# A change to a kernel

A Trainium2 kernel in Tile. Each change is traced through the code before it is run; then its result is given, and at the end why.

## The inputs

From the reference program:

~~~python
D_MODEL = 1024
BATCH = 1
SEQ = 1024
DEPTH = 1
CHUNK = 64
P_DIM = 256
SB_HEAD_DIM = 64
SB_WIDTH = 3 * D_MODEL // 8
SB_HEADS = SB_WIDTH // SB_HEAD_DIM
SB_QBLOCK = 128
ML_HEADS = 4
ML_WIDTH = 3 * D_MODEL // 8
ML_HEAD_DIM = ML_WIDTH // ML_HEADS
CONV_K = 4
SGU_WIDTH = D_MODEL - SB_WIDTH - ML_WIDTH
SGU_GROUPS = 4
SGU_GROUP_DIM = SGU_WIDTH // SGU_GROUPS
SGU_BLOCK = 128
IN_SPLITS = (SB_WIDTH, SB_WIDTH, SB_WIDTH, ML_WIDTH, ML_WIDTH, ML_WIDTH, ML_WIDTH, ML_HEADS, ML_HEADS, SGU_WIDTH, SGU_WIDTH)
N_IN = 3 * SB_WIDTH + 4 * ML_WIDTH + 2 * ML_HEADS + 2 * SGU_WIDTH
N_GROUPS = 4
EXPERTS_PER_GROUP = 8
N_EXPERTS = N_GROUPS * EXPERTS_PER_GROUP
TOP_K = 2
D_EXPERT = D_MODEL // 4
MOE_BLOCK = 512
EPS = 1e-6
kernel_name = "hymba_style_sb_mlstm_gmlp_hmoe_ple"
F32 = jnp.float32
~~~

The reference program's inputs, by name, type and shape:

~~~text
x: float32 [1, 1024, 1024]
p: float32 [1, 1, 1024, 256]
norm1_g: float32 [1, 1024]
w_in: float32 [1, 1024, 3208]
conv_w: float32 [1, 4, 768]
conv_b: float32 [1, 768]
igate_b: float32 [1, 4]
fgate_b: float32 [1, 4]
mnorm_g: float32 [1, 384]
sb_out_g: float32 [1, 384]
sgu_ln_g: float32 [1, 256]
sgu_ln_b: float32 [1, 256]
sgu_w: float32 [1, 4, 128, 128]
sgu_b: float32 [1, 4, 128]
sgu_out_g: float32 [1, 256]
w_out: float32 [1, 1024, 1024]
norm2_g: float32 [1, 1024]
router_gw: float32 [1, 1024, 4]
router_gb: float32 [1, 4]
router_ew: float32 [1, 1024, 32]
router_eb: float32 [1, 32]
w_gate: float32 [1, 32, 1024, 256]
w_up: float32 [1, 32, 1024, 256]
w_down: float32 [1, 32, 256, 1024]
ple_norm_g: float32 [1, 1024]
ple_gate_w: float32 [1, 1024, 1024]
ple_proj_w: float32 [1, 256, 1024]
final_g: float32 [1024]
~~~

## The kernel

This version passes the check below. Parts that the changes do not touch are left out, as marked.

~~~python
import math
from contextlib import ExitStack
import concourse.bass as bass
import concourse.tile as tile
from concourse import mybir
from concourse.bass import ds
from concourse.masks import make_identity
from concourse._compat import with_exitstack
F32 = mybir.dt.float32
F16 = mybir.dt.float16
I32 = mybir.dt.int32
AF = mybir.ActivationFunctionType
OP = mybir.AluOpType
AX = mybir.AxisListType
PSUM = bass.MemoryType.PSUM
DRAM = bass.MemoryType.DRAM
P = 128
S = 1024
D = 1024
NT = S // P
KT = D // P
EPS = 1e-6
SW = 64.0
ISW = 1.0 / SW
# ... lines 25 to 27 left out
HM = 4
DM = 96
WM = HM * DM
WU = 256
NG = 4
# ... lines 33 to 35 left out
NE = 32
EPG = 8
DE = 256
# ... lines 39 to 41 left out
NB = WM + 8
NWST = 6
FOUR = {mybir.EngineType.PE, mybir.EngineType.Activation, mybir.EngineType.DVE, mybir.EngineType.Pool}
@with_exitstack
def hybrid_kernel(ctx, tc, x, p, norm1_g, w_in, conv_w, conv_b, igate_b, fgate_b, mnorm_g, sb_out_g,
                  sgu_ln_g, sgu_ln_b, sgu_w, sgu_b, sgu_out_g, w_out, norm2_g,
                  router_gw, router_gb, router_ew, router_eb, w_gate, w_up, w_down,
                  ple_norm_g, ple_gate_w, ple_proj_w, final_g, out, dbg=None, stop=99):
    nc = tc.nc
    dbg = dbg or {}
    def pool(c, name, bufs=1, side="left", space=None):
        kw = {"space": space} if space is not None else {"side": side, "reuse_waits": "tile"}
        return c.enter_context(tc.tile_pool(name=name, bufs=bufs, **kw))
    const = pool(ctx, "const")
    dram = pool(ctx, "dram", space=DRAM)
    ps = pool(ctx, "ps", 1, space=PSUM)
    small = pool(ctx, "small", 4)
    jk = const.tile([P, D], F16, name="jk")
    turn = {}
    def bank(which, name, dt=F32, n=512):
        i = turn.get(which, 0)
        turn[which] = i + 1
        b = which[i % len(which)]
        return ps.tile([P, n], dt, tag="b" + b, name=name)
    def tap(name, view, src):
        if name in dbg:
            nc.sync.dma_start(view(dbg[name]), src)
    def rows(src, n):
        return bass.AP(tensor=src.tensor, offset=src.offset, ap=[[0, P], [1, n]])
    def rsq(ms, n, cnt, name, tag):
        a = small.tile([P, n], F32, name=name + "a", tag=tag + "a")
        nc.vector.tensor_scalar(a, ms, 1.0 / cnt, EPS, op0=OP.mult, op1=OP.add)
# ... lines 74 to 76 left out
    def rnorm(src, n, name, tag):
        ms = small.tile([P, 1], F32, name=name, tag=tag + "m")
        nc.scalar.activation(jk[:, :n], src, AF.Square, accum_out=ms)
        return rsq(ms, 1, n, name, tag)
    def split(hi, lo, src, scale):
        nc.scalar.activation(hi, src, AF.Copy, scale=scale)
        nc.vector.scalar_tensor_tensor(lo, src, scale, hi, op0=OP.mult, op1=OP.subtract)
    def mm3(o, a, w, first, last):
        nc.tensor.matmul(o, a[0], w[0], start=first, stop=False)
        nc.tensor.matmul(o, a[0], w[1], start=False, stop=False)
        nc.tensor.matmul(o, a[1], w[0], start=False, stop=last)
    nc.scalar.preload_act_table_set("natural_log_exp_and_others")
    nhalf = const.tile([P, 8], F32, name="nhalf")
    nc.vector.memset(nhalf, -0.5)
    ident = const.tile([P, P], F32, name="ident")
    make_identity(nc, ident)
    identh = const.tile([P, P], F16, name="identh")
    nc.vector.tensor_copy(identh, ident)
    negm = const.tile([P, P], F16, name="negm")
    nc.vector.memset(negm, 0.0)
    nc.gpsimd.affine_select(negm, negm, pattern=[[-1, P]], compare_op=OP.is_gt, fill=-60000.0,
                            base=0, channel_multiplier=1)
    wmask = const.tile([P, P], F32, name="wmask")
    nc.vector.memset(wmask, 0.0)
    nc.gpsimd.affine_select(wmask, wmask, pattern=[[1, P]], compare_op=OP.is_ge, fill=-1e30,
                            base=0, channel_multiplier=-1)
    tri = const.tile([P, P], F16, name="tri")
    nc.vector.memset(tri, 1.0)
    nc.gpsimd.affine_select(tri, tri, pattern=[[1, P]], compare_op=OP.is_gt, fill=0.0,
                            base=0, channel_multiplier=-1)
    ones = const.tile([P, P], F16, name="ones")
    nc.vector.memset(ones, 1.0)
    one1 = const.tile([P, 1], F32, name="one1")
    nc.vector.memset(one1, 1.0)
    gy = const.tile([P, D], F32, name="gy")
    COLS = const.tile([P, 4, NT, HM], F32, name="COLS")
    gates = const.tile([P, 2, NT, HM], F32, name="gates")
    vec = const.tile([P, 64], F32, name="vec")
    zqk = dram.tile([2 * WM, S], F32, name="zqk")
    zvb = dram.tile([S, HM * (DM + 1)], F32, name="zvb")
    zob = dram.tile([S, WM], F32, name="zob")
    zyc = dram.tile([S, WU], F32, name="zyc")
    mxd = dram.tile([NT * HM, P], F32, name="mxd")
# ... lines 120 to 126 stand in the diff
    hp = pool(cL, "hT")
    hTh = hp.tile([P, KT, S], F16, name="hTh")
    hTl = hp.tile([P, KT, S], F16, name="hTl")
    wp = pool(cL, "wp", 2)
    ev = pool(cL, "ev", 2)
    def load_w(name, cols):
        n = sum(c[1] for c in cols)
        wh = wp.tile([P, KT, NB], F16, name=name + "h", tag="wh")
        wl = wp.tile([P, KT, NB], F16, name=name + "l", tag="wl")
        parts = []
        for k0 in range(0, KT, 2):
            st = wp.tile([P, 2, NB], F32, name=f"{name}s{k0}", tag="wst", bufs=3)
            o = 0
            for c0, cn in cols:
                nc.sync.dma_start(st[:, :, o:o + cn],
                                  w_in[0, k0 * P:(k0 + 2) * P, c0:c0 + cn].rearrange("(k q) n -> q k n", q=P))
                o += cn
            parts.append((wh[:, k0:k0 + 2, :n], wl[:, k0:k0 + 2, :n], st[:, :, :n]))
        return wh, wl, parts
    def split_w(W):
        lo = lambda h, l, st: nc.vector.scalar_tensor_tensor(l, st, SW, h, op0=OP.mult, op1=OP.subtract)
        for n, (h, l, st) in enumerate(W[2]):
            if n:
                lo(*W[2][n - 1])
            nc.scalar.activation(h, st, AF.Copy, scale=SW)
            yield
        lo(*W[2][-1])
    def proj(name, m, n, ops, halves=True):
        pz = bank("012", name)
        for k in range(KT):
            a, w = ops(k)
            mm3(pz[:m, :n], a, w, k == 0, k == KT - 1)
            if halves and k == KT // 2 - 1:
                yield None
        yield pz
    def projT(name, W, c0, m, half):
        sl = slice(half * 512, half * 512 + 512)
        return proj(name, m, 512, lambda k: ([w[:, k, c0:c0 + m] for w in W[:2]], (hTh[:, k, sl], hTl[:, k, sl])))
    def projN(name, W, n, t, halves=True):
        sl = slice(t * P, t * P + P)
        return proj(name, P, n, lambda k: ((hTh[:, k, sl], hTl[:, k, sl]), [w[:, k, :n] for w in W[:2]]), halves)
    cR = ExitStack()
    yap = pool(cR, "yap", 1, "right")
    ya = yap.tile([P, NT, WA], F32, name="ya")
    cA = ExitStack()
    vp = pool(cA, "vp", 1, "right")
    V = vp.tile([P, NT, HA, 2, DA], F16, name="V")
    lgb = vp.tile([P, 2, WU], F32, name="lgb")
    swT = vp.tile([P, NG, P], F32, name="swT")
    uv = vp.tile([P, NT, 2, WU], F32, name="uv")
    qkp = pool(cA, "qkp", 2, "right")
    def qk_out(QK, qp, kp, half):
        QH, QL, KS = QK
        A, B = slice(0, 64), slice(64, 128)
        sl = slice(half * 512, half * 512 + 512)
        if qp is not None:
            for q, R in ((0, A), (1, B)):
                nc.scalar.activation(QH[R, q, sl], qp[R], AF.Copy, scale=ISW)
            for q, R in ((0, A), (1, B)):
                nc.vector.scalar_tensor_tensor(QL[R, q, sl], qp[R], ISW, QH[R, q, sl], op0=OP.mult, op1=OP.subtract)
            yield
            for T in (QH, QL):
                nc.sync.dma_start(T[B, 0, sl], T[A, 0, sl])
                nc.sync.dma_start(T[A, 1, sl], T[B, 1, sl])
        else:
            for q, R in ((0, A), (1, B)):
                nc.scalar.activation(KS[R, q, sl], kp[R], AF.Copy, scale=ISW)
            for q, R, O in ((0, A, B), (1, B, A)):
                nc.vector.scalar_tensor_tensor(KS[O, q, sl], kp[R], ISW, KS[R, q, sl],
                                               op0=OP.mult, op1=OP.subtract)
    def proj_qk(j, W, QK, *halves):
        for half in halves:
            yield projT(f"pq{j}{half}", W, 0, P, half), lambda pz: qk_out(QK, pz, None, half)
            yield projT(f"pk{j}{half}", W, P, P, half), lambda pz: qk_out(QK, None, pz, half)
    def qk_tiles(j):
        return [qkp.tile([P, 2, S], F16, name=f"{n}{j}", tag=n) for n in ("QH", "QL", "KS")]
    QKS = [qk_tiles(0)]
    with ExitStack() as cx:
        xp = pool(cx, "xp", 3, "right")
        g1 = xp.tile([P, D], F32, name="g1", bufs=1)
        vrow = xp.tile([64, P], F32, name="vrow", bufs=1)
        nc.vector.memset(vrow, 0.0)
        for t in range(NT):
            sl = slice(t * P, t * P + P)
            xt = xp.tile([P, D], F32, name=f"x{t}", tag="x")
            nc.sync.dma_start(xt, x[0, sl, :])
            if t == 0:
                nc.scalar.dma_start(g1, rows(norm1_g, D))
# ... lines 215 to 221 left out
            r = rnorm(xt, D, f"r1_{t}", "n1")
            nc.vector.scalar_tensor_tensor(xt, xt, r, g1, op0=OP.mult, op1=OP.mult)
            for k0 in (0, 4):
                pt = bank("56", f"pt{t}{k0}")
                for k in range(4):
                    nc.tensor.transpose(pt[:, k * P:(k + 1) * P], xt[:, (k0 + k) * P:(k0 + k + 1) * P], ident)
                split(hTh[:, k0:k0 + 4, sl], hTl[:, k0:k0 + 4, sl], pt.rearrange("p (k t) -> p k t", t=P), 1.0)
            *_, pz = projN(f"pv{t}", WV, WA, t)
            src = pz[:, :WA].rearrange("p (h d) -> p h d", d=DA)
            split(V[:, t, :, 0, :], V[:, t, :, 1, :], src, ISW)
# ... lines 232 to 236 left out
        nc.scalar.dma_start(vrow[8:16], ple_norm_g[0].rearrange("(k c) -> k c", c=P))
# ... lines 238 to 240 left out
        for src, o, n in ((sb_out_g, 0, WA), (mnorm_g, WA, WM), (sgu_out_g, WA + WM, WU)):
            nc.gpsimd.dma_start(gy[:, o:o + n], rows(src, n))
        pv = bank("56", "pvec")
        nc.tensor.transpose(pv[:, :64], vrow, ident[:64, :64])
        nc.vector.tensor_copy(vec, pv[:, :64])
        nc.gpsimd.dma_start(lgb[:, 0], rows(sgu_ln_g, WU))
        nc.gpsimd.dma_start(lgb[:, 1], rows(sgu_ln_b, WU))
        sw = xp.tile([P, NG, P], F32, name="sw", bufs=1)
        nc.sync.dma_start(sw, sgu_w[0].rearrange("g t s -> t g s"))
        nc.vector.memset(sw[0:64, :, 64:128], 0.0)
        pt = bank("56", "psw")
        for g in range(NG):
            nc.tensor.transpose(pt[:, g * P:(g + 1) * P], sw[:, g, :], ident)
        nc.vector.tensor_copy(swT, pt.rearrange("p (g t) -> p g t", t=P))
    at = pool(cA, "at", 2, "right")
    u2 = pool(cA, "u2", 2, "right")
    side = []
    fresh = []
    def advance():
        for g in list(side):
            if next(g, side) is side:
                side.remove(g)
    def sgu(i):
        u, vt = uv[:, i, 0], uv[:, i, 1].rearrange("p (g d) -> p g d", g=NG)
        st = u2.tile([P, NG, 6], F32, name=f"st{i}", tag="st")
        mv = u2.tile([P, NG, 2], F32, name=f"mv{i}", tag="mv")
        for g in range(NG):
            nc.vector.bn_stats(st[:, g], vt[:, g])
            nc.vector.bn_aggr(mv[:, g], st[:, g])
# ... lines 270 to 276 left out
        nc.gpsimd.tensor_tensor(vf, vf, lgb[:, 1], op=OP.add)
        yield
        pm = bank("012", f"pm{i}")
# ... lines 280 to 283 left out
        for g in range(NG):
            gs = slice(g * 64, g * 64 + 64)
            nc.vector.scalar_tensor_tensor(yc[:, gs], pm[:, gs], vec[:, 46 + g:47 + g], u[:, gs],
                                           op0=OP.add, op1=OP.mult)
        yield
        r = rnorm(yc, WU, f"ru{i}", "su")
# ... lines 290 to 292 left out
        tap("y", lambda d: d[i * P:(i + 1) * P, WA + WM:], yc)
    def uv_out(pz, a, t):
        nc.scalar.activation(uv[:, t, a], pz[:, :WU], AF.Copy, scale=ISW)
        yield
        if a and t == NT - 1:
            nc.scalar.activation(uv, uv, AF.Gelu_apprx_tanh)
            nc.scalar.preload_act_table_set("natural_log_exp_and_others")
            side.append(sgu_all())
    def proj_uv(a, W):
        for t in range(NT):
            yield projN(f"puv{a}{t}", W, WU, t, False), lambda pz: uv_out(pz, a, t)
    def sgu_all():
        live = []
        for n in range(2 * NT + 8):
            if n % 2 == 0 and n < 2 * NT:
                live.append(sgu(n // 2))
            for g in list(live):
                if next(g, side) is side:
                    live.remove(g)
            yield
    def ob_out(pz, t):
        zr = ev.tile([P, HM * (DM + 1)], F32, name=f"zob{t}", tag="zr", bufs=3)[:, :WM]
        nc.vector.tensor_scalar(gates[:, :, t], pz[:, WM:WM + 8].rearrange("p (q h) -> p q h", q=2), ISW, None, op0=OP.mult)
        nc.vector.tensor_scalar(zr, pz[:, :WM], -ISW, ZCLAMP, op0=OP.mult, op1=OP.min)
# ... lines 317 to 319 left out
        nc.scalar.activation(zr, zr, AF.Exp, scale=-1.0)
# ... lines 321 to 359 left out
        nc.scalar.activation(sg, sg, AF.Exp, scale=-1.0)
# ... lines 361 to 378 left out
        pt = bank("012", "grt")
# ... lines 380 to 394 left out
        pt = bank("012", "gre")
# ... lines 396 to 398 left out
        be = mi[:, HM + R:2 * R + HM]
# ... lines 400 to 404 left out
        pt = bank("012", "grm")
# ... lines 406 to 416 left out
        nc.scalar.activation(e3, m0, AF.Exp, scale=-1.0, bias=gb[:, 2:3])
        yield
        pt = bank("012", "grc")
# ... lines 420 to 423 left out
    class Step:
        def __init__(self, h, i):
            self.h, self.i, self.n = h, i, (i + 1) * P
# ... lines 427 to 456 left out
        def turned(self):
            h, i = self.h, self.i
            self.t = []
            for s0 in range(0, i + 1, 4):
                m = min(4, i + 1 - s0)
                pt = bank("56", f"at{h}{i}{s0}")
                for b in range(m):
                    nc.tensor.transpose(pt[:, b * P:(b + 1) * P], self.zc[:, (s0 + b) * P:(s0 + b + 1) * P], ident)
                self.t.append((m, pt))
# ... lines 466 to 482 left out
        def finish(self):
            h, i = self.h, self.i
            nc.vector.tensor_reduce(ya[:, i, h * DA:(h + 1) * DA], self.pa.rearrange("p l d -> p d l"),
                                    axis=AX.X, op=OP.add)
            if h == HA - 1:
                side.append(self.norm())
        def norm(self):
            i = self.i
            r = rnorm(ya[:, i], WA, f"ra{i}", "na")
            yield
            nc.vector.scalar_tensor_tensor(ya[:, i], ya[:, i], r, gy[:, 0:WA], op0=OP.mult, op1=OP.mult)
            tap("y", lambda d: d[i * P:(i + 1) * P, 0:WA], ya[:, i])
    def projections():
# ... lines 496 to 507 left out
        def run(groups, first):
            for g, (mms, then) in enumerate(groups):
                for pz in mms:
                    if pz is not None:
                        fresh.append(then(pz))
                    yield
                if g == first:
                    sp.append(split_w(nxt))
                    side.append(sp[0])
            for g in sp:
                for _ in g:
                    pass
            sp.clear()
# ... lines 521 to 527 left out
    with tc.manual_schedule(engines=FOUR):
# ... lines 529 to 563 left out
    wst = pool(ctx, "wst", NWST)
# ... lines 565 to 578 left out
    class Rows:
        def __init__(self, c):
            self.c, self.sl = c, slice(c * P, c * P + P)
        def load_m(self):
            c, sl = self.c, self.sl
# ... lines 584 to 592 left out
        def load_o(self):
            t, sl = self.c, self.sl
            self.yc = o2.tile([P, WU], F32, name=f"ycl{t}", tag="ycl")
            nc.sync.dma_start(self.yc, zyc[sl, :])
            self.xt = o2.tile([P, D], F32, name=f"xr{t}", tag="xr")
            nc.sync.dma_start(self.xt, x[0, sl, :])
        def decay(self):
# ... lines 600 to 619 left out
        def reads(self):
# ... lines 621 to 625 left out
            if c:
# ... lines 627 to 630 left out
                nc.vector.tensor_tensor(nd, nd, v97(pn), op=OP.add)
# ... lines 632 to 640 left out
            tap("hb_raw", lambda d: d[self.sl, :].rearrange("q (h d) -> q h d", d=DM), self.hh)
            self.sq = m2.tile([P, HM, DM], F32, name=f"jkm{c}", tag="jkm")
            nc.gpsimd.tensor_tensor(self.sq, self.hh, self.hh, op=OP.mult)
        def state(self):
            c = self.c
            if c == NT - 1:
                return
            pc = bank("3", f"pcs{c}")
# ... lines 649 to 653 left out
            else:
                for h in range(HM):
                    nc.vector.scalar_tensor_tensor(Cst[:, h], Cst[:, h], DC[:, c, h:h + 1], pc[:DM, h * 97:(h + 1) * 97],
                                                   op0=OP.mult, op1=OP.add)
        def gated(self):
            c, hh = self.c, self.hh
            ms = small.tile([P, HM], F32, name=f"msm{c}", tag="ms4")
            nc.vector.tensor_reduce(ms, self.sq, axis=AX.X, op=OP.add)
# ... lines 662 to 666 left out
            tap("y", lambda d: d[self.sl, WA:WA + WM], hf)
        def turned(self):
            t = self.c
            self.yT = o2.tile([P, 2, KT, P], F16, name=f"yT{t}", tag="yT")
            pts = []
            for a, y in enumerate((ya[:, t], self.yb)):
                pt = bank("67", f"yt{t}{a}")
                for b in range(3):
                    nc.tensor.transpose(pt[:, b * P:(b + 1) * P], y[:, b * P:(b + 1) * P], ident)
                nc.tensor.transpose(pt[:, 3 * P:], self.yc[:, a * P:(a + 1) * P], ident)
                pts.append(pt.rearrange("p (k t) -> p k t", t=P))
            for a, pt in enumerate(pts):
                split(self.yT[:, 0, 4 * a:4 * a + 4], self.yT[:, 1, 4 * a:4 * a + 4], pt, 1.0)
        def out_mm(self, nh):
            ns = slice(nh * 512, nh * 512 + 512)
            self.po = bank("01", f"po{self.c}{nh}")
            for j, k in enumerate(KMAP):
                mm3(self.po, (self.yT[:, 0, j], self.yT[:, 1, j]), (woh[:, k, ns], wol[:, k, ns]), j == 0, j == KT - 1)
        def residual(self, nh):
            t = self.c
            if nh == 0:
                self.h2 = o2.tile([P, D], F32, name=f"h2{t}", tag="h2")
            ns = slice(nh * 512, nh * 512 + 512)
            nc.vector.scalar_tensor_tensor(self.h2[:, ns], self.po, ISW, self.xt[:, ns], op0=OP.mult, op1=OP.add)
            if nh:
                nc.sync.dma_start(h2s[self.sl, :], self.h2)
                tap("h2", lambda d: d[self.sl, :], self.h2)
                self.r = rnorm(self.h2, D, f"ro{t}", "no")
        def normed(self):
            t = self.c
            nc.vector.scalar_tensor_tensor(self.xt, self.h2, self.r, g2, op0=OP.mult, op1=OP.mult)
            self.hl = o2.tile([P, 2, D], F16, name=f"hl{t}", tag="hl")
            nc.scalar.activation(self.hl[:, 0], self.xt, AF.Copy)
            eng = nc.vector if t == NT - 1 else nc.gpsimd
            eng.tensor_tensor(self.hl[:, 1], self.xt, self.hl[:, 0], op=OP.subtract)
            nc.sync.dma_start(hn2s[self.sl, :], self.hl.rearrange("p a n -> p (a n)"))
        def hidden(self):
            t = self.c
            self.hT = o2.tile([P, 2, KT, P], F16, name=f"h2T{t}", tag="h2T")
            for a in range(2):
                pt = bank("67", f"h2t{t}{a}", F16, 1024)
                for k in range(KT):
                    nc.tensor.transpose(pt[:, k * P:(k + 1) * P], self.hl[:, a, k * P:(k + 1) * P], identh)
                (nc.vector.tensor_copy if a else nc.scalar.copy)(self.hT[:, a], pt.rearrange("p (k t) -> p k t", t=P))
        def logits(self):
            t = self.c
            pr = bank("2", f"pr{t}")[:, :72].rearrange("p (a n) -> p a n", a=2)
            for k in range(KT):
                nc.tensor.matmul(pr.rearrange("p a n -> p (a n)"), self.hT[:, 0, k], wr[:, k].rearrange("p a n -> p (a n)"),
                                 start=(k == 0), stop=False)
                nc.tensor.matmul(pr[:, 0, :], self.hT[:, 1, k], wr[:, k, 0], start=False, stop=(k == KT - 1))
            ls = small.tile([P, 36], F32, name=f"ls{t}", tag="ls")
            nc.vector.tensor_reduce(ls, pr.rearrange("p a n -> p n a"), axis=AX.X, op=OP.add)
            lt = small.tile([P, 36], F32, name=f"lt{t}", tag="lt")
            nc.vector.scalar_tensor_tensor(lt, ls, ISW, rb, op0=OP.mult, op1=OP.add)
            tap("lg", lambda d: d[self.sl, :], lt)
# ... lines 723 to 725 left out
            nc.vector.tensor_reduce(gm, gl, axis=AX.X, op=OP.max)
# ... lines 727 to 733 left out
            nc.vector.tensor_reduce(top, eq, axis=AX.X, op=OP.max)
            nc.vector.tensor_scalar(eq, eq, top, -1e30, op0=OP.is_lt, op1=OP.mult)
            em = sm(NE, "em")
            nc.vector.tensor_tensor(em.rearrange("p (g e) -> p g e", e=EPG), el.rearrange("p (g e) -> p g e", e=EPG),
                                    eq.unsqueeze(2).to_broadcast([P, 4, EPG]), op=OP.add)
# ... lines 739 to 747 left out
            self.M = [sm(NE, "M1"), sm(NE, "M2")]
            for k in range(2):
                nc.vector.tensor_scalar(self.M[k], ei, xf[:, k:k + 1], None, op0=OP.is_equal)
            self.Mh = sm(NE, "Mh", F16)
            nc.vector.tensor_tensor(self.Mh, self.M[0], self.M[1], op=OP.add)
            dn = sm(1, "den")
            nc.vector.scalar_tensor_tensor(dn, dx, 1.0, gs, op0=OP.add, op1=OP.mult)
            nc.vector.reciprocal(dn, dn)
            nc.vector.tensor_scalar(vf32[:, t, 0, 2:3], dn, ISW, None, op0=OP.mult)
            nc.vector.scalar_tensor_tensor(vf32[:, t, 1, 2:3], dx, ISW, dn, op0=OP.mult, op1=OP.mult)
        def slots(self):
            t, sm, M = self.c, self.sm, self.M
            pp_ = bank("2", f"ppos{t}")[:, :NE]
            nc.tensor.matmul(pp_, tri, self.Mh, start=True, stop=False)
            nc.tensor.matmul(pp_, ones, Macc, start=False, stop=True)
            nc.vector.tensor_tensor(Macc, Macc, self.Mh, op=OP.add)
            slot = sm(NE, "slot")
            nc.vector.scalar_tensor_tensor(slot, pp_, float(NE), ei, op0=OP.mult, op1=OP.add)
# ... lines 766 to 769 left out
            for k in range(2):
                nc.gpsimd.tensor_copy(si[:, k:k + 1], sf[:, k:k + 1])
                s_ = nc.gpsimd.indirect_dma_start(
                    out=tab, out_offset=bass.IndirectOffsetOnAxis(ap=si[:, k:k + 1], axis=0),
                    in_=vals[:, t, k, :], in_offset=None)
                for o in sc:
                    tc.declare_no_dep(s_.ins, o.ins, reason="distinct rows")
                sc.append(s_)
    KMAP = (0, 1, 2, 6, 3, 4, 5, 7)
    T = [Rows(c) for c in range(NT)]
    nc.sync.dma_start(DC, bass.AP(tensor=dcd.tensor, offset=dcd.offset, ap=[[0, DM], [1, HM * NT]]).rearrange("p (s h) -> p s h", h=HM))
    T[0].load_m()
    T[1].load_m()
    with tc.tile_pool(name="wos", bufs=2, side="right", reuse_waits="tile") as wos:
        for k0 in range(0, KT, 2):
            st = wos.tile([P, 2, D], F32, name=f"wos{k0}", tag="wos")
            nc.sync.dma_start(st, w_out[0, k0 * P:(k0 + 2) * P, :].rearrange("(k q) n -> q k n", q=P))
            split(woh[:, k0:k0 + 2], wol[:, k0:k0 + 2], st, SW)
        nc.gpsimd.dma_start(g2, rows(norm2_g, D))
        wrs = wos.tile([P, KT, 36], F32, name="wrs", bufs=1)
        nc.sync.dma_start(wrs[:, :, 0:4], router_gw[0].rearrange("(k q) n -> q k n", q=P))
        nc.sync.dma_start(wrs[:, :, 4:36], router_ew[0].rearrange("(k q) n -> q k n", q=P))
        split(wr[:, :, 0], wr[:, :, 1], wrs, SW)
        nc.gpsimd.dma_start(rb[:, 0:4], rows(router_gb, 4))
        nc.gpsimd.dma_start(rb[:, 4:36], rows(router_eb, 32))
        fill = wos.tile([P, NE * S // P // 4, 4], I32, name="fill", bufs=1)
        nc.gpsimd.memset(fill, 0)
        nc.gpsimd.memset(fill[:, :, 0:2], BIG)
        for a in range(4):
            nc.gpsimd.dma_start(tab.rearrange("(a q r) c -> a q r c", q=P, a=4)[a], fill)
    wi = op_.tile([P, 4], F32, name="wi")
    nc.gpsimd.iota(wi, pattern=[[-1, 4]], base=4, channel_multiplier=0, allow_small_or_imprecise_dtypes=True)
    ei = op_.tile([P, NE], F32, name="ei")
    nc.gpsimd.iota(ei, pattern=[[1, NE]], base=0, channel_multiplier=0, allow_small_or_imprecise_dtypes=True)
    vals = op_.tile([P, NT, 2, 4], I32, name="vals")
    for k in range(2):
        nc.gpsimd.iota(vals[:, :, k, 0], pattern=[[P, NT]], base=0, channel_multiplier=1)
        nc.gpsimd.iota(vals[:, :, k, 1], pattern=[[P, NT]], base=k * S, channel_multiplier=1)
    nc.gpsimd.memset(vals[:, :, :, 3:4], 0)
    vf32 = vals.bitcast(F32)
    Macc = op_.tile([P, NE], F16, name="Macc")
    nc.vector.memset(Macc, 0.0)
    sc = []
    o2 = pool(cM, "o2", 2, "right")
    T[0].load_o()
    T[1].load_o()
    def load_e(e, wg, wu, wd):
        g = []
        for a, w in enumerate((wg, wu)):
            st = wst.tile([P, KT, DE], F32, name=f"gst{e}{a}", tag="wst")
            nc.sync.dma_start(st, w.rearrange("(k q) n -> q k n", q=P))
            g.append(st)
        st = wst.tile([P, 2, D], F32, name=f"dst{e}", tag="wst")
        nc.sync.dma_start(st, wd.rearrange("(k q) n -> q k n", q=P))
        return g, st
    def at_(c, f, *a):
        if 0 <= c < NT:
            getattr(T[c], f)(*a)
# ... lines 828 to 847 stand in the diff
    mxi = const.tile([1, 1], I32, name="mxi")
    cnti = const.tile([1, NE], I32, name="cnti")
    pcn = bank("2", "pcn")[:, :NE]
    nc.tensor.matmul(pcn, ones, Macc, start=True, stop=True)
    nc.vector.tensor_copy(cnt, pcn[0:1])
    mxc = const.tile([1, 1], F32, name="mxc")
    nc.vector.tensor_reduce(mxc, cnt, axis=AX.X, op=OP.max)
    nc.vector.tensor_copy(cnti, cnt)
    nc.vector.tensor_copy(mxi, mxc)
    tabs = const.tile([P, NE, 4], I32, name="tabs")
    nc.gpsimd.dma_start(tabs, tab[0:P * NE].rearrange("(q e) c -> q e c", e=NE))
    cM.close()
# ... lines 860 to 960 stand in the diff
                    with tc.If(n_e > b * CAP):
                        tb = ovc.tile([P, 4], I32, name="tbo")
                        nc.gpsimd.dma_start(tb, tab.rearrange("(b q e) c -> b q e c", q=CAP, e=NE)[ds(b, 1), :, ds(e, 1), :]
                                            .rearrange("b q e c -> q (b e c)"))
# ... lines 965 to 1010 stand in the diff
        'ple_norm_g', 'ple_gate_w', 'ple_proj_w', 'final_g']
_OUTS = [((1, 1024, 1024), 'float32')]
def kernel(**inputs):
    import numpy as _np
    import concourse.bacc as _bacc
    import concourse.tile as _tile
    from concourse import mybir as _mybir
    from concourse.bass_utils import run_bass_kernel_spmd as _run
    nc = _bacc.Bacc("TRN2", target_bir_lowering=False, num_devices=1)
    arrays, args = {}, []
    for name in _INS:
        a = _np.ascontiguousarray(inputs[name])
        arrays[f"in_{name}_dram"] = a
        args.append(nc.dram_tensor(f"in_{name}_dram", a.shape, _mybir.dt.from_np(a.dtype), kind="ExternalInput").ap())
    for i, (shape, dtype) in enumerate(_OUTS):
        dt = _mybir.dt.from_np(_np.dtype(dtype))
        args.append(nc.dram_tensor(f"out_{i}_dram", shape, dt, kind="ExternalOutput").ap())
    with _tile.TileContext(nc) as tc:
        hybrid_kernel(tc, *args)
    r = _run(nc, [arrays], core_ids=[0])
    got = tuple(r.results[0][f"out_{i}_dram"] for i in range(len(_OUTS)))
    return got[0]
~~~

## The check

Each version is built for the chip and then run in the instruction-level simulator with its race detector on. The run must end, and the outputs must be finite and agree with the reference within bounds. A version can fail by a data race, a semaphore race, a deadlock, NaN or inf, wrong values, a read of memory that it has not written, or a refusal by the build. The simulator fills memory that was never written with NaN and refuses most reads of bytes that still belong to an earlier tile. Tile gives a tile its slot at its first write; tiles of one tag take their slots in the order in which the code first writes them, while other ready work may be reordered; a deadlock over slots is found when the kernel is built. The race detector takes semaphore waits and drains, with what follows from them, as order. Queue order serves between TensorE's matmuls and transposes, except in the row-tile case below; on another engine it does not order a compute instruction's write after an earlier compute instruction's read, whatever the distance. It also counts as data races, when nothing orders them, two engines on one PSUM bank and 32-partition quadrant, reads included; two matmuls from different row tiles of one tiling mode into one bank and quadrant; and two Pool instructions in which different Q7 cores both read or both write the same 16 partitions, the cores being counted from each operand's start partition. A wait on an engine's compute instruction covers its earlier compute instructions. Most reads of SBUF or PSUM bytes last written under another tensor's name are refused, padding included.

## Change 1, to the kernel above

~~~diff
--- before.py
+++ after.py
@@ -120,7 +120,6 @@
     dcd = dram.tile([NT * HM, 1], F32, name="dcd")
     hn2s = dram.tile([S, 2 * D], F16, name="hn2s")
     h2s = dram.tile([S, D], F32, name="h2s")
-    pps = dram.tile([S, D], F32, name="pps")
     tab = dram.tile([S * NE, 4], I32, name="tab")
     ys = dram.tile([2 * S, D], F32, name="ys")
     cL = ExitStack()
@@ -828,20 +827,20 @@
     with tc.manual_schedule(engines=FOUR):
         at_(0, "decay")
         for s in range(NT + 5):
+            at_(s - 3, "residual", 1)
             at_(s, "scores")
-            at_(s - 3, "residual", 1)
-            at_(s - 4, "hidden")
+            at_(s - 1, "turned")
             at_(s - 2, "out_mm", 0)
             at_(s - 3, "normed")
             at_(s - 5, "slots")
             at_(s, "reads")
+            at_(s - 4, "hidden")
             at_(s - 2, "residual", 0)
             at_(s - 2, "out_mm", 1)
             at_(s, "state")
             at_(s, "gated")
+            at_(s + 1, "decay")
             at_(s - 4, "logits")
-            at_(s + 1, "decay")
-            at_(s - 1, "turned")
             at_(s + 2, "load_m")
             at_(s + 2, "load_o")
     cnt = const.tile([1, NE], F32, name="cnt")
@@ -860,101 +859,114 @@
     cO.close()
     cR.close()
     ysc = []
-    def expert(e, wg, wu, wd, tb, xg, wst, wx):
-        tbf = tb.bitcast(F32)
-        gw = [wx.tile([P, KT, 2 * DE], F16, name=f"g{a}{e}", tag=f"g{a}") for a in "hl"]
-        dw = [wx.tile([P, 2, D], F16, name=f"d{a}{e}", tag=f"d{a}") for a in "hl"]
-        for a, w in enumerate((wg, wu)):
-            st = wst.tile([P, KT, DE], F32, name=f"gst{e}{a}", tag="wst")
-            nc.sync.dma_start(st, w.rearrange("(k q) n -> q k n", q=P))
-            split(gw[0][:, :, a * DE:(a + 1) * DE], gw[1][:, :, a * DE:(a + 1) * DE], st, SW)
-        st = wst.tile([P, 2, D], F32, name=f"dst{e}", tag="wst")
-        nc.sync.dma_start(st, wd.rearrange("(k q) n -> q k n", q=P))
-        split(dw[0], dw[1], st, SW)
-        nc.gpsimd.indirect_dma_start(
-            out=xg.rearrange("p a k n -> p (a k n)"), out_offset=None, in_=hn2s,
-            in_offset=bass.IndirectOffsetOnAxis(ap=tb[:, 0:1], axis=0),
-            bounds_check=S - 1, oob_is_err=False)
-        xT = wx.tile([P, 2, KT, P], F16, name=f"xT{e}", tag="xT")
-        for a in range(2):
-            pt = bank("01", f"xt{e}{a}", F16, 1024)
+    class Expert:
+        def __init__(self, e, w, tb, xg, g, wx, wd):
+            self.e, self.tb, self.xg, self.g, self.wx, self.wd = e, tb, xg, g, wx, wd
+            self.w = w
+        def load(self):
+            self.st = load_e(self.e, *self.w)
+        def split_g(self, a):
+            if a == 0:
+                self.gw = [self.g.tile([P, KT, 2 * DE], F16, name=f"g{p_}{self.e}", tag=f"g{p_}") for p_ in "hl"]
+            cs = slice(a * DE, (a + 1) * DE)
+            split(self.gw[0][:, :, cs], self.gw[1][:, :, cs], self.st[0][a], SW)
+        def split_d(self):
+            self.dw = [self.wd.tile([P, 2, D], F16, name=f"d{p_}{self.e}", tag=f"d{p_}") for p_ in "hl"]
+            split(self.dw[0], self.dw[1], self.st[1], SW)
+        def gather(self):
+            nc.gpsimd.indirect_dma_start(
+                out=self.xg.rearrange("p a k n -> p (a k n)"), out_offset=None, in_=hn2s,
+                in_offset=bass.IndirectOffsetOnAxis(ap=self.tb[:, 0:1], axis=0),
+                bounds_check=S - 1, oob_is_err=False)
+        def turned(self):
+            self.xT = self.wx.tile([P, 2, KT, P], F16, name=f"xT{self.e}", tag="xT")
+            for a in range(2):
+                pt = bank("01", f"xt{self.e}{a}", F16, 1024)
+                for k in range(KT):
+                    nc.tensor.transpose(pt[:, k * P:(k + 1) * P], self.xg[:, a, k], identh)
+                (nc.vector.tensor_copy if a else nc.scalar.copy)(self.xT[:, a], pt.rearrange("p (k t) -> p k t", t=P))
+        def up(self):
+            self.pg = bank("23", f"pg{self.e}")
             for k in range(KT):
-                nc.tensor.transpose(pt[:, k * P:(k + 1) * P], xg[:, a, k], identh)
-            (nc.vector.tensor_copy if a else nc.scalar.copy)(xT[:, a], pt.rearrange("p (k t) -> p k t", t=P))
-        pg = bank("23", f"pg{e}")
-        for k in range(KT):
-            mm3(pg, (xT[:, 0, k], xT[:, 1, k]), (gw[0][:, k], gw[1][:, k]), k == 0, k == KT - 1)
-        sg_ = wx.tile([P, DE], F32, name=f"sgl{e}", tag="sgl")
-        nc.scalar.activation(sg_, pg[:, :DE], AF.Silu, scale=ISW)
-        hm = wx.tile([P, DE], F32, name=f"hm{e}", tag="hm")
-        nc.vector.scalar_tensor_tensor(hm, pg[:, DE:], ISW, sg_, op0=OP.mult, op1=OP.mult)
-        ph = bank("4", f"ph{e}")
-        for k in range(2):
-            nc.tensor.transpose(ph[:, k * P:(k + 1) * P], hm[:, k * P:(k + 1) * P], ident)
-        hT = wx.tile([P, 2, 2, P], F16, name=f"hT{e}", tag="hT")
-        split(hT[:, 0], hT[:, 1], ph[:, :2 * P].rearrange("p (k t) -> p k t", t=P), 1.0)
-        yo = wx.tile([P, D], F32, name=f"yo{e}", tag="yo")
-        for nh in range(2):
-            ns = slice(nh * 512, nh * 512 + 512)
-            pd = bank("56", f"pd{e}{nh}")
+                mm3(self.pg, (self.xT[:, 0, k], self.xT[:, 1, k]), (self.gw[0][:, k], self.gw[1][:, k]), k == 0, k == KT - 1)
+        def act(self):
+            sg_ = self.wx.tile([P, DE], F32, name=f"sgl{self.e}", tag="sgl")
+            nc.scalar.activation(sg_, self.pg[:, :DE], AF.Silu, scale=ISW)
+            self.hm = self.wx.tile([P, DE], F32, name=f"hm{self.e}", tag="hm")
+            nc.vector.scalar_tensor_tensor(self.hm, self.pg[:, DE:], ISW, sg_, op0=OP.mult, op1=OP.mult)
+        def hidden(self):
+            ph = bank("4", f"ph{self.e}")
             for k in range(2):
-                mm3(pd, (hT[:, 0, k], hT[:, 1, k]), (dw[0][:, k, ns], dw[1][:, k, ns]), k == 0, k == 1)
-            nc.scalar.activation(yo[:, ns], pd, AF.Copy, scale=tbf[:, 2:3])
-        s_ = nc.gpsimd.indirect_dma_start(
-            out=ys, out_offset=bass.IndirectOffsetOnAxis(ap=tb[:, 1:2], axis=0),
-            in_=yo, in_offset=None, bounds_check=2 * S - 1, oob_is_err=False)
-        for o in ysc if e != "o" else ():
-            tc.declare_no_dep(s_.ins, o.ins, reason="distinct rows")
-        ysc.append(s_)
-    cP = ExitStack()
-    c4 = ExitStack()
-    with ExitStack() as cp:
-        pj = pool(cp, "pj", 2, "right")
-        pw = [pj.tile([P, 2, D], F16, name=f"pj{a}", bufs=1) for a in "hl"]
-        st = wst.tile([P, 2, D], F32, name="pjs", tag="wst")
-        nc.sync.dma_start(st, ple_proj_w[0].rearrange("(k q) n -> q k n", q=P))
-        split(pw[0], pw[1], st, SW)
+                nc.tensor.transpose(ph[:, k * P:(k + 1) * P], self.hm[:, k * P:(k + 1) * P], ident)
+            self.hT = self.wx.tile([P, 2, 2, P], F16, name=f"hT{self.e}", tag="hT")
+            split(self.hT[:, 0], self.hT[:, 1], ph[:, :2 * P].rearrange("p (k t) -> p k t", t=P), 1.0)
+        def down(self):
+            self.pd = []
+            for nh in range(2):
+                ns = slice(nh * 512, nh * 512 + 512)
+                pd = bank("56", f"pd{self.e}{nh}")
+                for k in range(2):
+                    mm3(pd, (self.hT[:, 0, k], self.hT[:, 1, k]), (self.dw[0][:, k, ns], self.dw[1][:, k, ns]),
+                        k == 0, k == 1)
+                self.pd.append(pd)
+        def scaled(self):
+            self.yo = self.wx.tile([P, D], F32, name=f"yo{self.e}", tag="yo")
+            for nh, pd in enumerate(self.pd):
+                nc.scalar.activation(self.yo[:, nh * 512:nh * 512 + 512], pd, AF.Copy, scale=self.tb.bitcast(F32)[:, 2:3])
+        def scatter(self):
+            s_ = nc.gpsimd.indirect_dma_start(
+                out=ys, out_offset=bass.IndirectOffsetOnAxis(ap=self.tb[:, 1:2], axis=0),
+                in_=self.yo, in_offset=None, bounds_check=2 * S - 1, oob_is_err=False)
+            if self.e != "o":
+                for o in ysc:
+                    tc.declare_no_dep(s_.ins, o.ins, reason="distinct rows")
+                ysc.append(s_)
+        def run(self):
+            self.load()
+            self.split_g(0)
+            self.split_g(1)
+            self.split_d()
+            self.gather()
+            for f in (self.turned, self.up, self.act, self.hidden, self.down, self.scaled, self.scatter):
+                f()
+    gp = pool(ctx, "gp", 1, "right")
+    pps = gp.tile([P, NT, D], F32, name="pps")
+    gpool = pool(ctx, "gpool", 2, "right")
+    hp3 = pool(ctx, "hp3", 3, "right")
+    fg = hp3.tile([P, D], F32, name="fg", bufs=1)
+    g3 = hp3.tile([P, D], F32, name="g3", bufs=1)
+    E = [Expert(e, (w_gate[0, e], w_up[0, e], w_down[0, e]), tabs[:, e], None, gpool, None, None) for e in range(NE)]
+    pst = wst.tile([P, 2, D], F32, name="pjs", tag="wst")
+    nc.sync.dma_start(pst, ple_proj_w[0].rearrange("(k q) n -> q k n", q=P))
+    E[0].load()
+    E[1].load()
+    with tc.tile_pool(name="pj", bufs=2, side="right", reuse_waits="tile") as pj:
+        pw = gpool.tile([P, 2, 2, D], F16, name="pj", tag="gh")
+        pw = (pw[:, 0], pw[:, 1])
+        split(pw[0], pw[1], pst, SW)
         for t in range(NT):
             sl = slice(t * P, t * P + P)
             pt_ = pj.tile([P, 256], F32, name=f"pp{t}", tag="pp")
             nc.sync.dma_start(pt_, p[0, 0, sl, :])
-            ptr = bank("7", f"ptr{t}")
+            ptr = bank("4", f"ptr{t}")
             for k in range(2):
                 nc.tensor.transpose(ptr[:, k * P:(k + 1) * P], pt_[:, k * P:(k + 1) * P], ident)
             pT = pj.tile([P, 2, 2, P], F16, name=f"pT{t}", tag="pT")
             split(pT[:, 0], pT[:, 1], ptr[:, :2 * P].rearrange("p (k t) -> p k t", t=P), 1.0)
-            po_ = pj.tile([P, D], F32, name=f"ppo{t}", tag="ppo")
             for nh in range(2):
                 ns = slice(nh * 512, nh * 512 + 512)
-                pd = bank("7", f"ppd{t}{nh}")
+                pd = bank("56", f"ppd{t}{nh}")
                 for k in range(2):
                     mm3(pd, (pT[:, 0, k], pT[:, 1, k]), (pw[0][:, k, ns], pw[1][:, k, ns]), k == 0, k == 1)
-                nc.scalar.activation(po_[:, ns], pd, AF.Copy, scale=ISW)
-            nc.sync.dma_start(pps[sl, :], po_)
-    gp = pool(cP, "gp", 1, "right")
-    pgh = gp.tile([P, KT, D], F16, name="pgh")
-    pgl = gp.tile([P, KT, D], F16, name="pgl")
-    wx = pool(c4, "wx", 2)
-    xgp = pool(c4, "xgp")
-    NX = 3
-    xgs = []
-    for i in range(NX):
-        xg = xgp.tile([P, 2, KT, P], F16, name=f"xg{i}")
-        nc.gpsimd.memset(xg, 0.0)
-        xgs.append(xg)
-    for e in range(NE):
-        expert(e, w_gate[0, e], w_up[0, e], w_down[0, e], tabs[:, e], xgs[e % NX], wst, wx)
-    g3s = const.tile([P, KT], F32, name="g3s")
-    nc.vector.tensor_scalar(g3s, vec[:, 8:16], SW, None, op0=OP.mult)
-    for k0 in range(0, KT, 2):
-        st = wst.tile([P, 2, D], F32, name=f"pgs{k0}", tag="wst")
-        nc.sync.dma_start(st, ple_gate_w[0, k0 * P:(k0 + 2) * P, :].rearrange("(k q) n -> q k n", q=P))
-        for k in range(2):
-            split(pgh[:, k0 + k], pgl[:, k0 + k], st[:, k], g3s[:, k0 + k:k0 + k + 1])
-    c4.close()
+                nc.scalar.activation(pps[:, t, ns], pd, AF.Copy, scale=ISW)
+    E[0].split_g(0)
+    E[0].split_g(1)
+    def at_e(e, f, *a):
+        if 0 <= e < NE:
+            getattr(E[e], f)(*a)
     over = nc.values_load(mxi, min_val=0, max_val=S)
     with tc.If(over > CAP):
-        with tc.tile_pool(name="ovc", bufs=1) as ovc:
+        with tc.tile_pool(name="ovc", bufs=1, side="right") as ovc:
             with tc.For_i(0, NE) as e:
                 with tc.For_i(1, S // CAP) as b:
                     n_e = nc.values_load(cnti[:, ds(e, 1)], min_val=0, max_val=S)
@@ -965,46 +977,123 @@
                         xg = ovc.tile([P, 2, KT, P], F16, name="xgo")
                         nc.gpsimd.memset(xg, 0.0)
                         sq = lambda w: w[0, ds(e, 1)].rearrange("o k n -> (o k) n")
-                        expert("o", sq(w_gate), sq(w_up), sq(w_down), tb, xg, ovc, ovc)
-    fp = pool(cP, "fp", 1, "right")
-    g5 = pool(cP, "g5", 2, "left")
-    fg = fp.tile([P, D], F32, name="fg")
+                        Expert("o", (sq(w_gate), sq(w_up), sq(w_down)), tb, xg, ovc, ovc, ovc).run()
+    c4 = ExitStack()
+    xgp = pool(c4, "xgp", 1, "right")
+    wx = pool(c4, "wx", 2, "right")
+    NX = 3
+    xgs = [xgp.tile([P, 2, KT, P], F16, name=f"xg{i}") for i in range(NX)]
+    for xg in xgs:
+        nc.gpsimd.memset(xg, 0.0)
+    for e in range(NE):
+        E[e].xg, E[e].wx, E[e].wd = xgs[e % NX], wx, wx
+    E[0].split_d()
+    E[1].split_g(0)
+    h3s = []
+    def load_h3(t):
+        h3 = hp3.tile([P, D], F32, name=f"h3{t}", tag="h3")
+        nc.sync.dma_start(h3, h2s[t * P:(t + 1) * P, :])
+        h3s.append(h3)
     nc.gpsimd.dma_start(fg, rows(final_g, D))
-    for t in range(NT):
-        sl = slice(t * P, t * P + P)
-        h3 = g5.tile([P, D], F32, name=f"h3{t}", tag="h3", bufs=3)
-        nc.sync.dma_start(h3, h2s[sl, :])
-        y0 = g5.tile([P, 2, D], F32, name=f"y0{t}", tag="y0")
-        nc.sync.dma_start(y0, ys.rearrange("(k s) n -> s k n", k=2)[sl])
-        pq = g5.tile([P, D], F32, name=f"pq{t}", tag="pq")
-        nc.sync.dma_start(pq, pps[sl, :])
-        nc.vector.tensor_tensor(h3, h3, y0[:, 0], op=OP.add)
-        nc.vector.tensor_tensor(h3, h3, y0[:, 1], op=OP.add)
-        tap("h3", lambda d: d[sl, :], h3)
-        hn = g5.tile([P, D], F32, name=f"hn{t}", tag="hn")
-        r = rnorm(h3, D, f"rg{t}", "n3")
-        nc.vector.tensor_scalar(hn, h3, r, None, op0=OP.mult)
-        hT3 = g5.tile([P, 2, KT, P], F16, name=f"h3T{t}", tag="h3T")
-        for k0 in range(0, KT, 4):
-            pt = bank("01", f"h3t{t}{k0}")
-            for k in range(4):
-                nc.tensor.transpose(pt[:, k * P:(k + 1) * P], hn[:, (k0 + k) * P:(k0 + k + 1) * P], ident)
-            split(hT3[:, 0, k0:k0 + 4], hT3[:, 1, k0:k0 + 4], pt.rearrange("p (k t) -> p k t", t=P), 1.0)
-        gt = g5.tile([P, D], F32, name=f"gt{t}", tag="gt")
-        for nh in range(2):
+    nc.gpsimd.dma_start(g3, rows(ple_norm_g, D))
+    E[0].gather()
+    E[1].gather()
+    with tc.manual_schedule(engines=FOUR):
+        E[0].turned()
+        for e in range(NE + 2):
+            at_e(e + 2, "load")
+            at_e(e - 2, "scatter")
+            at_e(e + 2, "gather")
+            at_e(e, "up")
+            if e:
+                at_e(e + 1, "split_g", 0)
+            if e:
+                at_e(e, "split_d")
+            at_e(e, "act")
+            at_e(e + 1, "turned")
+            at_e(e, "hidden")
+            at_e(e + 1, "split_g", 1)
+            at_e(e - 1, "down")
+            at_e(e - 1, "scaled")
+            if e == NE - 2:
+                pst = []
+                for n in range(4):
+                    st = wst.tile([P, KT, DE], F32, name=f"pgs{n}", tag="wst")
+                    nc.sync.dma_start(st, ple_gate_w[0][:, n * DE:(n + 1) * DE].rearrange("(k q) n -> q k n", q=P))
+                    pst.append(st)
+                for t in range(3):
+                    load_h3(t)
+        pg_ = []
+        for n in range(4):
+            if n % 2 == 0:
+                pg_.append([gpool.tile([P, KT, 2 * DE], F16, name=f"pg{a}{n}", tag=f"g{a}") for a in "hl"])
+            cs = slice((n % 2) * DE, (n % 2 + 1) * DE)
+            split(pg_[-1][0][:, :, cs], pg_[-1][1][:, :, cs], pst[n], SW)
+    c4.close()
+    g5 = pool(ctx, "g5", 2, "right")
+    class Gate:
+        def __init__(self, t):
+            self.t, self.sl = t, slice(t * P, t * P + P)
+        def load(self):
+            t = self.t
+            if t >= 3:
+                load_h3(t)
+            self.h3 = h3s[t]
+            self.y0 = g5.tile([P, 2, D], F32, name=f"y0{t}", tag="y0", bufs=3)
+            nc.sync.dma_start(self.y0, ys.rearrange("(k s) n -> s k n", k=2)[self.sl])
+        def add(self):
+            for a in range(2):
+                nc.vector.tensor_tensor(self.h3, self.h3, self.y0[:, a], op=OP.add)
+            tap("h3", lambda d: d[self.sl, :], self.h3)
+            self.r = rnorm(self.h3, D, f"rg{self.t}", "n3")
+        def norm(self):
+            self.hn = g5.tile([P, D], F32, name=f"hn{self.t}", tag="hn")
+            nc.vector.scalar_tensor_tensor(self.hn, self.h3, self.r, g3, op0=OP.mult, op1=OP.mult)
+        def turned(self):
+            t = self.t
+            self.hT = g5.tile([P, 2, KT, P], F16, name=f"h3T{t}", tag="h3T")
+            for k0 in range(0, KT, 4):
+                pt = bank("01", f"h3t{t}{k0}")
+                for k in range(4):
+                    nc.tensor.transpose(pt[:, k * P:(k + 1) * P], self.hn[:, (k0 + k) * P:(k0 + k + 1) * P], ident)
+                split(self.hT[:, 0, k0:k0 + 4], self.hT[:, 1, k0:k0 + 4], pt.rearrange("p (k t) -> p k t", t=P), 1.0)
+        def mm(self, nh):
+            if nh == 0:
+                self.gt = g5.tile([P, D], F32, name=f"gt{self.t}", tag="gt")
+            self.pg = bank("2356", f"pgt{self.t}{nh}")
+            for k in range(KT):
+                mm3(self.pg, (self.hT[:, 0, k], self.hT[:, 1, k]), (pg_[nh][0][:, k], pg_[nh][1][:, k]), k == 0, k == KT - 1)
+        def gate(self, nh):
             ns = slice(nh * 512, nh * 512 + 512)
-            pg = bank("2356", f"pgt{t}{nh}")
-            for k in range(KT):
-                mm3(pg, (hT3[:, 0, k], hT3[:, 1, k]), (pgh[:, k, ns], pgl[:, k, ns]), k == 0, k == KT - 1)
-            nc.scalar.activation(gt[:, ns], pg, AF.Tanh, scale=0.5 * ISW)
-        nc.vector.tensor_scalar(gt, gt, 0.5, 0.5, op0=OP.mult, op1=OP.add)
-        nc.gpsimd.tensor_tensor(gt, gt, pq, op=OP.mult)
-        nc.vector.tensor_tensor(h3, h3, gt, op=OP.add)
-        r = rnorm(h3, D, f"rf{t}", "n4")
-        ot = g5.tile([P, D], F32, name=f"ot{t}", tag="ot")
-        nc.vector.scalar_tensor_tensor(ot, h3, r, fg, op0=OP.mult, op1=OP.mult)
-        nc.sync.dma_start(out[0, sl, :], ot)
-    cP.close()
+            nc.scalar.activation(self.gt[:, ns], self.pg, AF.Tanh, scale=0.5 * ISW)
+            nc.vector.scalar_tensor_tensor(self.gt[:, ns], self.gt[:, ns], 1.0, pps[:, self.t, ns], op0=OP.add, op1=OP.mult)
+            nc.vector.scalar_tensor_tensor(self.h3[:, ns], self.gt[:, ns], 0.5, self.h3[:, ns], op0=OP.mult, op1=OP.add)
+        def out(self):
+            r = rnorm(self.h3, D, f"rf{self.t}", "n4")
+            nc.vector.scalar_tensor_tensor(self.gt, self.h3, r, fg, op0=OP.mult, op1=OP.mult)
+            nc.sync.dma_start(out[0, self.sl, :], self.gt)
+    G = [Gate(t) for t in range(NT)]
+    def at_g(t, f, *a):
+        if 0 <= t < NT:
+            getattr(G[t], f)(*a)
+    G[0].load()
+    G[1].load()
+    with tc.manual_schedule(engines=FOUR):
+        at_g(0, "add")
+        at_g(0, "norm")
+        at_g(0, "turned")
+        at_g(1, "add")
+        at_g(1, "norm")
+        for t in range(NT + 1):
+            at_g(t + 2, "load")
+            at_g(t - 1, "gate", 1)
+            at_g(t, "mm", 0)
+            at_g(t - 1, "out")
+            at_g(t + 2, "add")
+            at_g(t + 1, "turned")
+            at_g(t, "gate", 0)
+            at_g(t, "mm", 1)
+            at_g(t + 2, "norm")
 _INS = ['x', 'p', 'norm1_g', 'w_in', 'conv_w', 'conv_b', 'igate_b', 'fgate_b', 'mnorm_g', 'sb_out_g',
         'sgu_ln_g', 'sgu_ln_b', 'sgu_w', 'sgu_b', 'sgu_out_g', 'w_out', 'norm2_g',
         'router_gw', 'router_gb', 'router_ew', 'router_eb', 'w_gate', 'w_up', 'w_down',
~~~

### Trace

1. Hunks in order.
 - The DRAM tile `pps` is removed.
 - The `Rows` loop is reordered: `residual(s-3,1)` moves before `scores`, `turned(s-1)` before `out_mm`, `hidden(s-4)` after `reads`, and `decay(s+1)` before `logits`. Banks 0, 1, 2, 6, 7 and `o2` tags with 2 slots are touched.
 - `expert` becomes class `Expert`, with `wst` prefetch through `load_e` and a software pipeline under `manual_schedule`.
 - `pps` becomes an SBUF tile. New pools are `gp`, `gpool`, `hp3` and `c4`.
 - The overflow block moves before the experts and now stages through the shared `wst`.
 - The final stage becomes class `Gate`. `g3` is applied in the norm, and the gate weights sit in `gpool` slots.

2. Rows loop, data order. At s=3: `residual(0,1)` reads `po(0,1)`, made by `out_mm(0,1)` at s=2. `turned(2)` reads `self.yb` from `gated(2)` at s=2. `out_mm(1,0)` reads yT(1), made by `turned(1)` at s=2. `normed(0)` follows `residual(0,1)`. At s=5, `hidden(1)` reads hl(1) from `normed(1)` at s=4, and `slots(0)` follows `logits(0)` at s=4. At the last trip s=12, `slots(7)` follows `logits(7)` at s=11. No attribute is read before it is set.

3. Can a 2-slot tag cycle there? yT(s-1) takes the slot of yT(s-3), last read by `out_mm(s-3,1)` at trip s-1. `normed(s-3)` now precedes `hidden(s-4)`, so hl(s-3) is written while hl(s-4) is live. It takes the slot of hl(s-5), read at trip s-1, so two are live and two exist. h2T is made and consumed inside one trip.

4. Banks: `out_mm(s-2,0)` writes bank 0, whose last reader `residual(s-3,0)` ran at s-1. Bank 1 is cleared by `residual(s-3,1)`, now at the head of the trip. `turned` and `hidden` take two tiles each of "67", and each drains before the other starts. The lines of `scores` and `reads` that name their banks are left out. The printed moves only exchange their order with stages on 0/1, 2 and 6/7.

5. Loads in `wst`, `NWST = 6`. `pjs`, three of E0 and three of E1 make seven. The seventh waits for `split(pw[0], pw[1], pst, SW)`, which needs only `pjs` and the first `gh` slot. The `p` loads after it in the code wait, from t=2, for the transposes of t-2, so this resolves.

6. Does the overflow block deadlock on `wst`? Before it, `E[0].split_g(0)` and `(1)` free two slots; dst0 and E1's three remain, and their splits come after the block. `Expert("o").load()` wants three; in code order only two are free, so one more release is needed. The release can come from `E[1].split_g(0)`, which reads only its own `self.st[0][0]` and writes a `gpool` tile. The block is outside `manual_schedule`, so that split, though written after the block, is ready work that can go before it. No cycle. The next loop trip starts with gsto0 after the back edge.

7. Order of `ys` writes: the "o" scatter now comes first, and it is not in `ysc`, so the main scatters keep their tracked dependence on it. Main scatters are declared independent of one another as before, with distinct rows. `Gate.load` reads `ys` after all of them.

8. Expert pipeline, `wst`. Before the loop dst0 and gst1_0 are split, so gst1_1 and dst1 remain. e=0: load E2, five live. `split_g(1,1)` frees one. e=1: dst1 and E2's three are live; load E3 wants three, and the third waits for `split_g(2,0)` or `split_d(1)`, both ahead of any use of E3. The middle trip e=15 has the same count. The sync queue holds nothing behind that load that those splits need.

9. `gpool`, 2 slots. gh order: pj, E0, E1 (pj's slot, after the projections), E2 at e=1 (E0's slot; `up(0)` ran at e=0). In general `split_g(e+1,0)` at trip e takes the slot read by `up(e-1)`. `split_g(1,0)` occurs once, before the loop, since `if e:` skips it at e=0; `split_d(0)` likewise.

10. Others. `split_d(e)` takes the slot of dw(e-2), read by `down(e-2)` at e-1. `turned(e+1)` takes xT(e-1), read by `up(e-1)`. `gather(e+2)` writes `xgs[(e+2)%3]`, last read by `turned(e-1)` at e-2. yo(e-1) takes the slot of yo(e-3), scattered at e-1. At e=33 `scatter(31)` closes. The three xg tiles are memset before any gather, so skipped rows are finite.

11. Tail at e=30: four `pgs` tiles beside dst31 make five of six slots. `pg` n=0 takes E30's gh slot, n=2 E31's after `up(31)`. Columns n*256 land in `pg_[n//2]`, half n%2, so `pg_[nh]` holds columns nh*512 onward, as `mm(nh)` assumes.

12. Gate arithmetic: h3·r·g3 in `norm` with weights scaled by `SW` equals the old fold of `g3s`. Then (tanh+1)·pps·0.5 + h3 equals the old sigmoid form. `pps[:, t]` holds rows t·128 onward, all written by ACT. `rows(ple_norm_g, D)` is a broadcast load like that of `norm1_g`.

13. Gate slots. t=1: `load(3)` needs h3(0)'s slot, released by the STT of `out(0)` in the same trip; that STT needs `gate(0,1)`, ahead of it, and writes gt, not a DMA result. The out DMA behind the load on sync is awaited only by gt(2) at t=2. hn(2) at t=0 follows `turned(0)`; hT(t+1) follows `mm(t-1,1)`; y0 has 3 slots and `add` drains them early. `self.pg` is consumed by `gate(t,0)` before `mm(t,1)` replaces it. Inside `Gate.out`, `out[0, ...]` resolves to the kernel argument, as class names are not in a method's scope.

14. Space: wst 48 KiB, pps 32, gpool 32, hp3 20, c4 12+38, or g5 48 later, plus about 18 of constants and small: about 200 against about 208 KiB in the Trainium skill's SBUF page. Some pool lines are left out, but `cM`, `cO` and `cR` are closed by then. PSUM keeps the same eight tags. Operands: ACT, DVE and PE touch PSUM; the Pool engine handles only SBUF and DMA.

15. Weighing. No fault was followed to a failure. The riskiest new access is the third `wst` tile of the overflow expert, closed by the `split(self.gw[0][:, :, cs], ..., self.st[0][a], SW)` of `E[1].split_g(0)`, which frees a slot without needing the block. Next is `load_h3(3)` behind `out(0)`, closed by the STT reading `self.h3` before `add(3)`. The forecast is a pass, with remaining doubt over the left-out lines and slots within the conditional block.

Verdict before the run: it passes the check (chance of passing: 83 in 100).

### Result

The version passed the check.

## Why change 1 passed

A near version deadlocked:

~~~text
DeadlockException: Deadlock detected!
Tile pjs_6700 (needed by I-6701, InstDMACopy from kernel.py::945) is waiting for a slot of tag 'wst' of pool 'wst' (bufs=6); all of that tag's slots are held by dst0_6688, dst1_6694, gst00_6684, gst01_6686, gst10_6690, gst11_6692.
Tile h33_10265 (needed by I-10266, InstDMACopy from kernel.py::995) is waiting for a slot of tag 'h3' of pool 'hp3' (bufs=3); all of that tag's slots are held by h30_10034, h31_10036, h32_10038.
Tile pT2_6757 (needed by I-6758, InstActivation from kernel.py::82) is waiting for a slot of tag 'pT' of pool 'pj' (bufs=2); all of that tag's slots are held by pT0_6709, pT1_6733.
[cut]
~~~

From that version to this one:

~~~diff
--- before.py
+++ after.py
@@ -828,18 +828,18 @@
         at_(0, "decay")
         for s in range(NT + 5):
+            at_(s - 3, "residual", 1)
             at_(s, "scores")
-            at_(s - 3, "residual", 1)
-            at_(s - 4, "hidden")
+            at_(s - 1, "turned")
             at_(s - 2, "out_mm", 0)
             at_(s - 3, "normed")
             at_(s - 5, "slots")
             at_(s, "reads")
+            at_(s - 4, "hidden")
             at_(s - 2, "residual", 0)
             at_(s - 2, "out_mm", 1)
             at_(s, "state")
             at_(s, "gated")
+            at_(s + 1, "decay")
             at_(s - 4, "logits")
-            at_(s + 1, "decay")
-            at_(s - 1, "turned")
             at_(s + 2, "load_m")
             at_(s + 2, "load_o")
@@ -937,4 +937,6 @@
     g3 = hp3.tile([P, D], F32, name="g3", bufs=1)
     E = [Expert(e, (w_gate[0, e], w_up[0, e], w_down[0, e]), tabs[:, e], None, gpool, None, None) for e in range(NE)]
+    pst = wst.tile([P, 2, D], F32, name="pjs", tag="wst")
+    nc.sync.dma_start(pst, ple_proj_w[0].rearrange("(k q) n -> q k n", q=P))
     E[0].load()
     E[1].load()
@@ -942,7 +944,5 @@
         pw = gpool.tile([P, 2, 2, D], F16, name="pj", tag="gh")
         pw = (pw[:, 0], pw[:, 1])
-        st = wst.tile([P, 2, D], F32, name="pjs", tag="wst")
-        nc.sync.dma_start(st, ple_proj_w[0].rearrange("(k q) n -> q k n", q=P))
-        split(pw[0], pw[1], st, SW)
+        split(pw[0], pw[1], pst, SW)
         for t in range(NT):
             sl = slice(t * P, t * P + P)
@@ -1024,5 +1024,4 @@
                 for t in range(3):
                     load_h3(t)
-        at_e(NE - 1, "scatter")
         pg_ = []
         for n in range(4):
~~~

The tightest place is the shared six-slot tag `wst`. `pjs` and the three tiles of each of `E[0].load()` and `E[1].load()` make seven. Here `pst = wst.tile([P, 2, D], F32, name="pjs", tag="wst")` and its load stand before both calls. The seventh is then `dst1`, and it needs only `split(pw[0], pw[1], pst, SW)` to free a slot.

The near version loaded both experts first. Its message names `pjs` waiting for `wst` while `dst0`, `gst00`, `gst01`, `dst1`, `gst10` and `gst11` hold all six. The code and Tile's rule that tiles of one tag are first written in code order close the cycle. `E[0].split_g` would free `gst00` and `gst01`, but its tile of tag `gh` comes after `pj`, which uses that tag too and is written by the split that needs `pjs`. The remaining four are freed only later.

The `pT2` line fits as a consequence: `pT0` and `pT1` are likely held because the projection matmuls need `pw`. `h33` is likely stalled work further on. The removed extra `at_e(NE - 1, "scatter")` does not appear in the printed message.

On a chip. No chip run of this version is shown, and a pass in the simulator leaves that open.

The trace in hindsight. Step 5 decided it: seven `wst` tiles for six slots, with the seventh needing only the `pjs` split and "the first `gh` slot". It did not spell out what the opposite load order would do. Recounted: 48 KiB `wst`, 32 `gpool`, 20 `hp3`, 12+38 `c4`, 48 `g5`; four tiles still unsplit before the overflow block in code order, five live at e=0, five at e=30. Step 1 errs in one detail: `gp` and `c4` also stood in the version before, and `c4` is an `ExitStack`, so of the four it lists only `gpool` and `hp3` are new pools. Steps 2 and 4 leaned on left-out lines for `self.yb` and the banks of `scores` and `reads`. The build shows no slot cycle, which settles the doubts of steps 6 and 13; whether the run took the overflow branch is not printed.

To carry over. When loads are prefetched through a shared slot tag, count the tiles before the first consumer, and check that what releases a slot does not need a tile of another tag first written after work that waits for that slot.
